# A change to a kernel

A Trainium2 kernel in raw Bass. Each change is traced through the code before it is run; then its result is given, and at the end why.

## The inputs

From the reference program:

~~~python
D_MODEL = 1024
BATCH = 1
SEQ = 512
DEPTH = 1
DEC_BATCH = 8
DEC_SEQ = 4
PAST_LEN = 1024
PAGE_SIZE = 128
GLA_HEADS = 4
GLA_DK = 64
GLA_DV = 128
GLA_GATE_RANK = 16
GLA_TAU = 16.0
GLA_CHUNK = 16
GLA_WIDTH = GLA_HEADS * GLA_DV
NSA_HEADS = 8
NSA_KV_GROUPS = 2
NSA_REP = NSA_HEADS // NSA_KV_GROUPS
NSA_DH = 64
NSA_WIDTH = NSA_HEADS * NSA_DH
KV_WIDTH = NSA_KV_GROUPS * NSA_DH
CMP_STRIDE = 16
CMP_LEN = 2 * CMP_STRIDE
SEL_BLOCK = 64
SEL_PER = SEL_BLOCK // CMP_STRIDE
SEL_TOP_N = 16
WINDOW = 512
Q_BLOCK = 64
D_FF = 2816
CONV_W = 3
RMS_EPS = 1e-6
BIG = 1e30
IN_SIZES = (GLA_HEADS * GLA_DK, GLA_HEADS * GLA_DK, GLA_WIDTH, GLA_GATE_RANK, GLA_WIDTH,
            NSA_WIDTH, KV_WIDTH, KV_WIDTH, KV_WIDTH, KV_WIDTH, KV_WIDTH, KV_WIDTH, 3 * NSA_HEADS)
D_IN = sum(IN_SIZES)
kernel_name = "hymba_gla_nsa_convffn_step"
~~~

The reference program's inputs, by name, type and shape:

~~~text
x_prompt: float32 [1, 512, 1024]
x_sample: float32 [8, 4, 1024]
cache_kv: float32 [1, 80, 128, 4, 2, 64]
cache_win: float32 [1, 8, 512, 2, 2, 64]
state_gla: float32 [1, 8, 4, 64, 128]
state_conv: float32 [1, 8, 2, 2816]
page_table: int32 [8, 8]
c_prompt: float32 [1, 1024]
c_sample: float32 [8, 1024]
norm1: float32 [1, 1024]
norm2: float32 [1, 1024]
w_ada: float32 [1, 1024, 6144]
b_ada: float32 [1, 6144]
w_in: float32 [1, 1024, 2856]
w_gla_a: float32 [1, 16, 256]
b_gla_a: float32 [1, 256]
gla_norm: float32 [1, 512]
q_norm: float32 [1, 64]
kc_norm: float32 [1, 64]
ks_norm: float32 [1, 64]
kw_norm: float32 [1, 64]
w_ck: float32 [1, 32, 64, 64]
w_cv: float32 [1, 32, 64, 64]
nsa_norm: float32 [1, 512]
w_out: float32 [1, 1024, 1024]
w_up: float32 [1, 1024, 2816]
w_gate: float32 [1, 1024, 2816]
conv_w: float32 [1, 3, 2816]
conv_b: float32 [1, 2816]
w_down: float32 [1, 2816, 1024]
~~~

## The kernel

This version passes the check below. Parts that the changes do not touch are left out, as marked.

~~~python
from contextlib import ExitStack
import numpy as np
import concourse.bass as bass
from concourse import mybir
F32 = mybir.dt.float32
I32 = mybir.dt.int32
F32R = mybir.dt.float32r
ALU = mybir.AluOpType
ACT = mybir.ActivationFunctionType
AX = mybir.AxisListType
P = 128
D = 1024
KD = D // P
SEQ = 512
NB = 8
TS = 4
NS = NB * TS
PAIRS = NB // 2
PR = 2 * 8 * TS
TOK = SEQ + NS
HALF = TOK // 2
QT = SEQ // P
TILES = QT + 1
ROWS = [P] * QT + [NS]
PAST = 1024
PAGES = PAST // P
H = 4
DK = 64
# ... lines 29 to 31 left out
G = 2
R = 4
DH = 64
# ... lines 35 to 38 left out
NSEL = PAST // 64
WIN = 512
DF = 2816
FT = DF // P
EPS = 1e-6
BIG = 1e30
SEQS = 1 + NB
TAU = 16.0
# ... lines 47 to 52 stand in the diff
             ("w", C_KC + 512, C_END - C_KC - 512), ("a", 9), ("a", 10), ("a", 11)])
SLOT = KD * 528
PLACE = [0, 1, 2, 3, 0, 1, 0, 1, 0, 0, 0, 1, 0, 0, 1, 0, 1, 0]
# ... lines 56 to 71 left out
def constant_columns():
    at, cols = 0, {}
# ... lines 74 to 80 stand in the diff
CC, CW = constant_columns()
def constants():
    c = np.zeros((P, CW), np.float32)
    def put(name, a):
        a = np.asarray(a, np.float32)
        c[:a.shape[0], CC[name][0]:CC[name][0] + a.shape[1]] = a
    slope = 2.0 ** -np.arange(1, G * R + 1)
# ... lines 88 to 105 left out
    rs, rt = slope[row // TS][:, None], (row % TS)[:, None]
# ... lines 107 to 113 left out
    put("dcbias", rs * (PAST + rt - (CST * np.arange(NCS)[None] + CMP - 1)))
    g = np.arange(PR) // (R * TS)
    put("group", (g[:, None] == g[None]) & (row[:, None] % TS == row[None] % TS))
# ... lines 117 to 122 stand in the diff
    def __init__(self, eng, sem):
        self.eng, self.sem, self.base, self.n, self.i, self.per = eng, sem, 0, 0, None, 0
    def mark(self, ins):
        ins.then_inc(self.sem, 1)
        self.n += 1
    def settle(self):
        at = self.base + self.n
        self.eng.wait_ge(self.sem, at if self.i is None else self.i * self.per + at)
    def link(self, ins):
        self.mark(ins)
        self.settle()
    def enter(self, i, per):
        self.base, self.n, self.i, self.per = self.base + self.n, 0, i, per
    def leave(self, turns):
        assert self.n == self.per, (self.n, self.per)
        self.base, self.n, self.i = self.base + turns * self.per, 0, None
def hybrid_layer(nc, A, out, cst):
    scr_gate = nc.dram_tensor("scr_gate", (2, G * R, TS, 3, PAIRS), F32, kind="Internal").ap()
    scr_o = nc.dram_tensor("scr_o", (NB, G, R, TS, DH), F32, kind="Internal").ap()
    with ExitStack() as ctx:
        def sb(name, shape, dt=F32):
            return ctx.enter_context(nc.sbuf_tensor(name, shape, dt))
        def sem(name):
            return ctx.enter_context(nc.semaphore(name))
        ctx.enter_context(nc.allow_non_contiguous_dma(reason="small gathers of gates and scalars"))
        twin = [ctx.enter_context(nc.psum_tensor(f"bank{n}", [P, 2, 512], F32)) for n in ("01", "23", "47", "56")]
        bank = [twin[n][:, h, :] for n, h in ((0, 0), (0, 1), (1, 0), (1, 1), (2, 0), (3, 0), (3, 1), (2, 1))]
# ... lines 150 to 159 left out
        with ExitStack() as scope:
            feat, ring, z, gr, qk, room = [scope.enter_context(nc.sbuf_tensor(n, sh, F32)) for n, sh in shapes.items()]
        same_place = {n: sb(n + "_r", sh, F32R) for n, sh in shapes.items()}
        qT, kT = qk[:, 0:R, :], qk[:, R:R + 4, :]
        def rounded(ap):
            return bass.AP(tensor=same_place[ap.tensor.name], offset=ap.offset, ap=ap.ap)
        def high_part(ap):
            return rounded(ap).bitcast(F32)
# ... lines 168 to 170 left out
        cols = sb("cols", [P, 74])
# ... lines 172 to 174 left out
        gates = sb("gates", [P, TILES, 24])
        qgain = sb("qgain", [P, 1])
        nss = sb("nss", [P, TILES])
        gss = sb("gss", [P, TILES, H + 1])
        table = sb("table", [1, NB * PAGES], I32)
        x = room[:, 14000:14000 + TILES * D].rearrange("p (t d) -> p t d", d=D)
        def at(a, *shape, rows=P):
            n = 1
            for s in shape:
                n *= s
            v = room[0:rows, a:a + n]
            if len(shape) == 2:
                return v.rearrange("p (a b) -> p a b", b=shape[1])
            if len(shape) == 3:
                return v.rearrange("p (a b c) -> p a b c", b=shape[1], c=shape[2])
            return v
        def const(name, rows=P):
            return cs[0:rows, CC[name][0]:CC[name][1]]
        def spread(ap, n):
            return ap.unsqueeze(len(ap.shape)).to_broadcast(list(ap.shape) + [n])
        def among(ap, n):
            return ap.unsqueeze(1).to_broadcast([ap.shape[0], n] + list(ap.shape[1:]))
# ... lines 197 to 221 left out
        S = at(0, 2, DV)
        att, kdT, kdsT, utmp = at(256, 2, 2, P), at(768, 2, P), at(1024, 2, P, rows=NS), at(1280, DV)
        s0 = at(16560, NB, 2, DV)
# ... lines 225 to 240 stand in the diff
        dsel, dwin = at(7168, PAST + NS, rows=PR), at(8224, WIN + NS, rows=PR)
        dpt = at(8768, 15, PR)
# ... lines 243 to 272 left out
        rstd_ok, xn_ok, xn_t, feat_ok = map(sem, ("rstd_ok", "xn_ok", "xn_t", "feat_ok"))
# ... lines 274 to 278 left out
        la_out, la_ok, lal_ok, lag_ok, b_out, dl_ok, ex_ok, glaq_ok = map(
            sem, ("la_out", "la_ok", "lal_ok", "lag_ok", "b_out", "dl_ok", "ex_ok", "glaq_ok"))
        dec_ok, keyc_ok, att_out, att_ok, o_out, o_ok = map(
            sem, ("dec_ok", "keyc_ok", "att_out", "att_ok", "o_out", "o_ok"))
        ld_s0, vm_ok, sg_out, sg_ok = map(sem, ("ld_s0", "vm_ok", "sg_out", "sg_ok"))
        gla_over, ld_wk, ld_wv = map(sem, ("gla_over", "ld_wk", "ld_wv"))
        bd_zero = [sem("bd_zero_k"), sem("bd_zero_v")]
# ... lines 286 to 295 stand in the diff
        st_o, ld_o = map(sem, ("st_o", "ld_o"))
        mx_act, mx_dve, mx_t, mx_ok = map(sem, ("mx_act", "mx_dve", "mx_t", "mx_ok"))
        gs_ok, init_ok = sem("gs_ok"), sem("init_ok")
        ld_w, ld_u = [[sem(f"ld_{n}{k}") for k in range(2)] for n in "wu"]
        ld_d = [[sem(f"ld_d{k}{h}") for h in range(2)] for k in range(2)]
        w_high_ok, w_split, u_high_ok, u_split, d_high_ok, d_split = map(
            sem, ("w_high_ok", "w_split", "u_high_ok", "u_split", "d_high_ok", "d_split"))
        fh_ok, fl_ok, ah_ok, al_ok = map(sem, ("fh_ok", "fl_ok", "ah_ok", "al_ok"))
        y_ok, res_ok, a_ok = [[sem(f"{n}_ok{k}") for k in range(2)] for n in ("y", "res", "a")]
        y_out, yt_out = map(sem, ("y_out", "yt_out"))
        u_out, cv_ok, cvd_ok, gel_ok = map(sem, ("u_out", "cv_ok", "cvd_ok", "gel_ok"))
# ... lines 307 to 313 stand in the diff
            mine = [u for u in UNITS if u[1] == n]
            done_a, done_u = done_a + (item[0] == "a"), done_u + len(mine)
# ... lines 316 to 328 left out
        def unit_home(unit):
# ... lines 330 to 332 left out
            return {"gqk": gqk[:, j, 0:SEQ], "ga": gaT[:, 0:SEQ], "gr": gr[:, j, 0:SEQ]}[name]
        def piece_home(s, w):
            if w == 6:
# ... lines 336 to 342 stand in the diff
            eng.wait_ge(s, n + (2 if s in PRIMED_TWICE else 1))
        block = ctx.enter_context(nc.Block())
        @block.sync
        def _(sp):
            for s in PRIMED:
                sp.sem_inc(s, 1)
# ... lines 349 to 415 left out
            def load_values(i):
                for s in range(2):
# ... lines 418 to 424 stand in the diff
                        sp.dma_start(vpage[:, s, n * P:(n + 1) * P],
                                     cache[bass.ds(page, 1), :, 384:512].rearrange("a p c -> (a p) c")).then_inc(ld_v, 16)
# ... lines 427 to 439 left out
            with sp.Fori(0, KD // 2) as i:
                for s in range(2):
# ... lines 442 to 444 left out
                    sp.dma_start(slot[:, 0:H, :], w_out[0:H * DV, col].rearrange(
                        "(k p) n -> p k n", p=P)).then_inc(ld_w[s], 16)
                    for g in range(G):
# ... lines 448 to 454 stand in the diff
                for s in range(2):
                    primed(sp, u_split, i * 2 + (s - 1))
                    for j in range(2):
                        sp.dma_start(u_raw[s][:, j * KD * P:(j + 1) * KD * P].rearrange("p (k n) -> p k n", k=KD),
                                     w_ug[j][:, :, bass.ds(i * 2 * P + s * P, P)]).then_inc(ld_u[s], 16)
# ... lines 460 to 493 left out
        def _(pool):
# ... lines 495 to 500 left out
                pool.tensor_scalar(vm[0][:, b, :], z[0:NS, QT, 0:H * DV], const("seqmask", NS)[:, b:b + 1], None,
                                   ALU.mult).then_inc(vm_ok, 1)
# ... lines 503 to 508 left out
            pool.dma_start(out[6].rearrange("l b (p hh) d e -> (l b hh d) p e", p=2), S).then_inc(st_gla, 16)
            pool.wait_ge(gla_over, 1)
            pool.dma_start(out[7].rearrange("l b (p hh) d e -> (l hh d) b p e", p=2), s0).then_inc(st_gla, 16)
# ... lines 512 to 517 stand in the diff
                               gates[b * TS:(b + 1) * TS, QT, :].rearrange("t (j h) -> t j h", j=3)).then_inc(st_gate, 16)
            pool.wait_ge(kv_ok, 1)
            pool.dma_start(kv_p[0, 0].rearrange("(t p) a g d -> p t (a g d)", p=P),
                           z[:, 0:QT, Z_KC:Z_KW]).then_inc(st, 16)
            pool.dma_start(kv_s[0].rearrange("b t a g d -> (b t) (a g d)"), z[0:NS, QT, Z_KC:Z_KW]).then_inc(st, 16)
# ... lines 523 to 557 left out
        def _(pe):
            def flip(dst, src, n=P):
                return pe.transpose(dst, src, ident[0:n, 0:n])
# ... lines 561 to 692 left out
            for h in range(H):
                p, part = h // 2, slice((h % 2) * DK, (h % 2 + 1) * DK)
# ... lines 695 to 703 left out
            for h in range(H):
                p, part = h // 2, slice((h % 2) * DK, (h % 2 + 1) * DK)
# ... lines 706 to 718 left out
            for half in range(2):
# ... lines 720 to 722 left out
                for h in range(H):
                    p, part = h // 2, slice((h % 2) * DK, (h % 2 + 1) * DK)
# ... lines 725 to 776 left out
            for t in range(QT):
# ... lines 778 to 780 left out
                pe.wait_ge(cp_ok, t + 1)
                if t >= 2:
                    pe.wait_ge(cpt_ok, t - 1)
                for g in range(G):
# ... lines 785 to 835 stand in the diff
                    pe.wait_ge(ld_kw, i * 32 + 16 * (s + 1))
                elif w % 3 == 0:
# ... lines 838 to 844 left out
            def sample_turn(i, following):
# ... lines 846 to 853 left out
                for s in range(2):
                    rs, q = slice(s * NS, (s + 1) * NS), qbd[:, s].rearrange("p g r -> p (g r)")
# ... lines 856 to 897 left out
                for s in range(2):
                    rs = slice(s * NS, (s + 1) * NS)
# ... lines 900 to 906 left out
                    pe.matmul(bank[7][rs, P:2 * P], dpt[0:NS, 13, rs], z[0:NS, QT, Z_VW:Z_VW + P], start=False, stop=True)
                    last = pe.matmul(bank[7][rs, 2 * P:3 * P], dpt[0:NCS, 14, rs], dvc[:, s, :], start=True, stop=True)
# ... lines 909 to 926 stand in the diff
            def split_product(dst, high, low, x_high, x_low, first, last):
                pe.matmul(dst, rounded(high), rounded(x_high), start=first, stop=False)
                pe.matmul(dst, rounded(high), rounded(x_low), start=False, stop=False)
                return pe.matmul(dst, rounded(low), rounded(x_high), start=False, stop=last)
            def residual_product(first):
                tiles = FT if first else KD
# ... lines 933 to 981 left out
        def _(act_eng):
            a = act_eng
            steps = Steps(a, act_steps)
            def root(dst, src, scale):
                steps.link(a.activation(dst, src, ACT.Ln, bias=eps[0:src.shape[0]], scale=scale))
                return a.activation(dst, dst, ACT.Exp, scale=-0.5)
# ... lines 988 to 1019 left out
            def decays(step):
# ... lines 1021 to 1023 left out
                for c in range(NCH):
                    n = (c + 1) * CH
                    last = a.activation(decay[u][:, c, 0:n], bT[:, p, t * P:t * P + n], ACT.Exp,
                                        bias=ref[:, p, t, c:c + 1], scale=-1.0)
# ... lines 1028 to 1056 left out
            a.activation(qT[:, :, SEQ:TOK], bank[0][:, 0:R * NS].rearrange("p (r n) -> p r n", r=R), ACT.Copy,
                         scale=qgain[:, 0:1]).then_inc(qT_ok, 1)
            a.activation(silu, gr[:, :, :], ACT.Exp, scale=-1.0).then_inc(mx_act, 1)
            for t in range(TILES):
# ... lines 1061 to 1066 left out
                a.activation(at(1408, 512)[0:m], z[0:m, t, 0:512], ACT.Square).then_inc(mx_act, 1)
            a.wait_ge(gs_ok, TILES)
            root(gss[:, :, 0:H], gss[:, :, 0:H], 1.0 / DV).then_inc(mx_act, 1)
            a.wait_ge(cmp_pe, 4)
            root(krs[:, 0:NCP], bank[6][:, 0:NCP], 1.0 / DH).then_inc(cmp_act, 1)
# ... lines 1072 to 1094 stand in the diff
            def sample_turn(i, following):
                def pieces(lo, hi):
# ... lines 1097 to 1103 left out
                a.activation(pc, pc, ACT.Exp, bias=dsm[:, 0:1], scale=-1.0, accum_out=dsm[:, 1:2]).then_inc(da_act, 1)
                pieces(2, 14)
                primed(a, da_dve, i * 10 + 8)
                a.activation(dsel, dsel, ACT.Exp, bias=dsm[:, 2:3], scale=-1.0, accum_out=dsm[:, 4:5])
# ... lines 1108 to 1113 stand in the diff
                steps.leave(PAIRS - 1)
# ... lines 1115 to 1123 stand in the diff
                    a.dma_start(z[b * TS:(b + 1) * TS, QT, Z_Q:Z_Q + 512].rearrange(
                        "t (r g d) -> t r g d", g=G, d=DH)[:, :, g, :],
                        scr_o[b, g].rearrange("r t d -> t r d")).then_inc(ld_o, 16)
            a.wait_ge(ld_o, 16 * 2 * NB)
# ... lines 1128 to 1140 stand in the diff
                    primed(a, y_out, i * 2 + (s - 1))
                    a.sem_inc(passed, 1)
                    a.activation(rounded(w_high[s]), w_raw[s], ACT.Copy).then_inc(w_high_ok, 1)
            def rounded_up(i, s):
                a.wait_ge(ld_u[s], i * 32 + 32)
                primed(a, u_out, i * 2 + (s - 1))
                a.sem_inc(passed, 1)
                a.activation(rounded(u_high[s]), u_raw[s], ACT.Copy).then_inc(u_high_ok, 1)
            primed(a, res_ok[0], KD)
            primed(a, res_ok[1], KD)
# ... lines 1151 to 1157 stand in the diff
                taps = conv[:, bass.ds(n, 1), :].rearrange("p a c -> p (a c)")
                inp = cin[:, s, :].rearrange("p (b c) -> p b c", c=6)
# ... lines 1160 to 1164 left out
                a.activation(cv[:, s, :], up, ACT.Identity, bias=taps[:, 19:20],
                             scale=taps[:, 18:19]).then_inc(cv_ok, 1)
# ... lines 1167 to 1198 left out
        def _(v):
            steps = Steps(v, dve_steps)
# ... lines 1201 to 1220 left out
            def norm(turn):
                first = 3 * KD * turn
# ... lines 1223 to 1356 left out
            for half in range(2):
                v.wait_ge(sg_out, 4 + half)
                for p in range(2):
                    part = s0[:, 4 * half:4 * half + 4, p, :]
# ... lines 1361 to 1370 left out
            for t in range(TILES):
# ... lines 1372 to 1374 left out
                rs = sq[0:m, t, 0:8].rearrange("p (g r) -> p g r", g=G)
# ... lines 1376 to 1418 left out
            v.wait_ge(mx_act, TILES + 2)
            for t in range(TILES):
# ... lines 1421 to 1438 stand in the diff
                                   op0=ALU.mult, op1=ALU.mult).then_inc(cmp_dve, 1)
            def block_weights(t):
                u = t % 2
                s, mn, rs = csc[u], cmn[:, u, :], crs[:, u, :]
                v.wait_ge(cs_out, t + 1)
                if t >= 2:
                    v.wait_ge(cpt_out, t - 1)
                bias = const("cbias")[:, t * 256:(t + 1) * 256].rearrange("p (h n) -> p h n", n=32)
                for g in range(G):
                    last = v.tensor_tensor(s[:, g * R:(g + 1) * R, :],
                                           bank[u + 2 * g][:, 0:P].rearrange("p (h n) -> p h n", n=32),
                                           bias[:, g * R:(g + 1) * R, :], ALU.add)
                link(last)
                link(v.tensor_reduce(mn, s, AX.X, ALU.min))
# ... lines 1453 to 1510 stand in the diff
                        part = slice(g * DH, (g + 1) * DH)
                        last = v.tensor_copy(qbd[part, s, g].rearrange("p (r t) -> p r t", r=R),
                                             qT[part, :, bass.ds(i * 2 * TS + (SEQ + s * TS), TS)])
                last.then_inc(dq_ok, 1)
            def sample_turn(i, following):
# ... lines 1516 to 1551 left out
                link(v.tensor_tensor(peq, peq, const("block", PR)[:, 1:15], ALU.mult))
                link(v.tensor_reduce(dsm[:, 7:8], peq, AX.X, ALU.max))
                link(v.tensor_scalar(drop, const("block", PR), dsm[:, 7:8], BIG, ALU.is_equal, ALU.mult))
# ... lines 1555 to 1569 left out
                link(v.scalar_tensor_tensor(out=o, in0=bank[7][0:PR, P:2 * P], scalar=dsm[:, 5:6], in1=o,
                                            op0=ALU.mult, op1=ALU.add))
# ... lines 1572 to 1597 stand in the diff
                            ALU.mult).then_inc(mx_ok, 1)
            def residual(first):
                gate = (2 + 3 * first) * KD
                with v.Fori(0, KD // 2) as i:
                    for s in range(2):
# ... lines 1603 to 1615 left out
                        v.tensor_tensor(xp, bank[4 + s][:, :].rearrange("p (t c) -> p t c", t=QT), xp,
                                        ALU.add).then_inc(res_ok[s], 1)
                        xs = x[0:NS, QT, col]
# ... lines 1619 to 1637 stand in the diff
                    n = i * 2 + s
                    up = span[2 * s]
# ... lines 1640 to 1685 left out
~~~

## The check

Each version is built for the chip and then run in the instruction-level simulator with its race detector on. The run must end, and the outputs must be finite and agree with the reference within bounds. A version can fail by a data race, a semaphore race, a deadlock, NaN or inf, wrong values, a read of memory that it has not written, or a refusal by the build. The simulator fills memory that was never written with NaN and refuses most reads of bytes that still belong to an earlier tile.

## Change 1, to the kernel above

~~~diff
--- before.py
+++ after.py
@@ -47,6 +47,7 @@
 C_GQ, C_GV, C_GA, C_GR, C_NQ, C_KC, C_END = 0, 512, 1024, 1040, 1552, 2064, 2856
 Z_GV, Z_Q, Z_KC, Z_VC, Z_KS, Z_VS, Z_KW, Z_VW, Z_NG = 0, 512, 1024, 1152, 1280, 1408, 1536, 1664, 1792
 ZW = Z_NG + 3 * G * R
+PTW = 1664
 STREAM = ([("a", n) for n in range(4)]
           + [("w", 0, 512), ("w", C_GA, 528), ("w", C_GV, 512),
              ("w", C_NQ, 512), ("a", 4), ("a", 5), ("a", 6), ("w", C_KC, 512), ("a", 7), ("a", 8),
@@ -74,7 +75,7 @@
     for name, width in (("ident", P), ("eps", 1), ("dist", SEQ), ("cbias", QT * G * R * 32), ("cmask", QT * 32),
                         ("tri", P), ("tri16", P), ("stri", NS), ("stri16", NS), ("pair", P),
                         ("sbias", PAST), ("nbias", PAIRS * NS), ("wbias", WIN), ("dcbias", NCS + 1),
-                        ("group", PR), ("seqmask", NB), ("block", NSEL), ("slope", G * R)):
+                        ("group", PR), ("seqmask", NB), ("block", NSEL), ("slope", G * R), ("ones", P)):
         cols[name] = (at, at + width)
         at += width
     return cols, at
@@ -117,6 +118,7 @@
     put("seqmask", b[:, None] == np.arange(NB)[None])
     put("block", np.tile(np.arange(NSEL), (P, 1)))
     put("slope", np.tile(slope, (P, 1)))
+    put("ones", np.ones((P, P)))
     put("eps", np.full((P, 1), EPS))
     return c
 class Steps:
@@ -225,16 +227,17 @@
         vm = [at(6048, 4, H * DV, rows=NS), at(9696, 4, H * DV, rows=NS)]
         wga, bga = at(11264, 256, rows=16), at(11520, 256, rows=1)
         wc = [ring[:, kv, 0:CMP * P].rearrange("p (j e) -> p j e", j=CMP) for kv in range(2)]
-        kcn, ksq, krs = at(6656, 32), at(6688, 32), at(6720, 32)
-        vrep, vcr = at(6752, 4, 32), at(8608, G, R * DH)
-        vcr = vcr.rearrange("p g (r d) -> p g r d", r=R)
-        csc = [at(7008 + 256 * n, G * R, 32) for n in range(2)]
-        cpt = [at(7520 + 256 * n, 2, P) for n in range(2)]
-        cmn, crs = at(8032, 2, G * R), at(8048, 2, G * R)
-        qcur, hbias = at(8096, SEQ), at(8608, G, SEQ)
-        sc = [at(9632 + 512 * n, SEQ) for n in range(4)]
-        pt = [at(11680 + 512 * n, SEQ) for n in range(2)]
-        smn, srs, sfac = at(12704, 4), at(12708, 4), at(12712, 4)
+        hb = at(0, 2 * R, SEQ)
+        osq = [hb[:, 2 * r, :] for r in range(R)]
+        pt = [[at(4096 + (2 * n + g) * PTW, PTW) for g in range(G)] for n in range(2)]
+        cpt = at(10752, G, SEQ)
+        kcn, ksq, krs = at(11776, 32), at(11808, 32), at(11840, 32)
+        vrep, vcr = at(11872, 4, 32), at(12000, P)
+        csc = [at(12128 + 256 * n, G * R, 32) for n in range(2)]
+        cmn, crs = at(12640, 2, G * R), at(12656, 2, G * R)
+        smn, srs, sfac = at(12672, 8), at(12680, 8), at(12688, 8)
+        orr = at(13488, SEQ)
+        sc = [z[:, n, Z_Q:Z_Q + SEQ] for n in range(4)] + [feat[:, n, 0:SEQ] for n in range(4)]
         kpage, kwin = at(14000, PAGES, 384), at(17072, 4, P)
         vpage, vwin = at(11416, 2, PAGES * P), at(17584, 2, 4 * P)
         dTc, dTs, dTw = at(0, 2, 2, PAST), at(4096, 2, PAST), at(6144, 2, WIN)
@@ -286,10 +289,12 @@
         st, st_y = sem("st"), sem("st_y")
         st_gla, st_gate = sem("st_gla"), sem("st_gate")
         cmp_pe, cmp_dve, cmp_act = map(sem, ("cmp_pe", "cmp_dve", "cmp_act"))
-        cs_out, cs_ok, ce_ok, cp_ok, cpt_out, cpt_ok, co_out, co_ok = map(
-            sem, ("cs_out", "cs_ok", "ce_ok", "cp_ok", "cpt_out", "cpt_ok", "co_out", "co_ok"))
-        qcur_ok, s_out, s_ok, e_ok, t_out, t_ok, pv_out, pv_ok = map(
-            sem, ("qcur_ok", "s_out", "s_ok", "e_ok", "t_out", "t_ok", "pv_out", "pv_ok"))
+        cs_out, cs_ok, ce_ok, cp_ok, cpt_out, cpt_ok = map(
+            sem, ("cs_out", "cs_ok", "ce_ok", "cp_ok", "cpt_out", "cpt_ok"))
+        hb_free, hb_ok, s_out, s_ok, e_ok, f_ok, t_out, ta_ok, td_ok = map(
+            sem, ("hb_free", "hb_ok", "s_out", "s_ok", "e_ok", "f_ok", "t_out", "ta_ok", "td_ok"))
+        pv_out, op_out, osq_ok, ov_ok, ss_out, orr_ok, mg_t = map(
+            sem, ("pv_out", "op_out", "osq_ok", "ov_ok", "ss_out", "orr_ok", "mg_t"))
         ld_k, ld_kw, v_free, passed = [sem("ld_k0"), sem("ld_k1")], sem("ld_kw"), sem("v_free"), sem("passed")
         ld_v, dt_out, dt_act, dq_ok = map(sem, ("ld_v", "dt_out", "dt_act", "dq_ok"))
         da_pe, da_dve, da_act = map(sem, ("da_pe", "da_dve", "da_act"))
@@ -307,7 +312,15 @@
         ut_t, ut_ok = sem("ut_t"), sem("ut_ok")
         dve_steps, act_steps = sem("dve_steps"), sem("act_steps")
         GD = 16
-        ATT = [(g, br, t) for g in range(G) for br in range(2) for t in range(QT)]
+        ATT = [(r, br, t, g) for r in range(R) for br in range(2) for t in range(QT) for g in range(G)]
+        NU = len(ATT)
+        def copied(u):
+            on_dve = [ATT[n][2] == 0 for n in range(u + 1)]
+            return (td_ok, sum(on_dve)) if on_dve[u] else (ta_ok, u + 1 - sum(on_dve))
+        def pt_home(u):
+            r, br, t, g = ATT[u]
+            first = pt[br][g][:, t * P:(t + 1) * P]
+            return bass.AP(tensor=first.tensor, offset=first.offset, ap=[first.ap[0], [384, t + 1], [1, P]])
         DONE = []
         done_a = done_u = done_s = 0
         for n, item in enumerate(STREAM):
@@ -336,7 +349,7 @@
                 return dTw[:, s, :]
             half = slice((w // 3) * 512, (w // 3 + 1) * 512)
             return dTs[:, s, half] if w % 3 == 2 else dTc[:, w % 3, s, half]
-        PRIMED = [s_ok, t_ok, pv_ok, pv_out, t_out, s_out, dt_out, da_dve, yt_out, v_free,
+        PRIMED = [dt_out, da_dve, yt_out, v_free,
                   *y_ok, *res_ok, *a_ok]
         PRIMED_TWICE = [y_out, u_out, w_split, u_split]
         def primed(eng, s, n):
@@ -418,7 +431,7 @@
                     pages = page_numbers(i, s)
                     if s == 0:
                         if isinstance(i, int):
-                            primed(sp, pv_ok, 64)
+                            sp.wait_ge(pv_out, 2 * R)
                         else:
                             primed(sp, v_free, i)
                     for n, page in enumerate(pages):
@@ -448,7 +461,7 @@
                         sp.dma_start(slot[g * DH:(g + 1) * DH, H:KD, :],
                                      w_out[H * DV + g * R * DH:H * DV + (g + 1) * R * DH, col].rearrange(
                                          "(r d) n -> d r n", d=DH)).then_inc(ld_w[s], 16)
-            sp.wait_ge(mx_t, KD + 1)
+            sp.wait_ge(mx_t, 1)
             sp.wait_ge(st, 16 * 12)
             w_ug = [A[n][0].rearrange("(k p) n -> p k n", p=P) for n in ("w_up", "w_gate")]
             with sp.Fori(0, FT // 2) as i:
@@ -512,6 +525,14 @@
             for kv, n in ((1, -2), (0, -1)):
                 pool.wait_ge(*DONE[n])
                 pool.memset(wc[kv][DH:P, :, 0:DH], 0.0).then_inc(bd_zero[kv], 1)
+            pool.wait_ge(bd_zero[0], 2)
+            pool.wait_ge(bd_zero[1], 2)
+            pool.wait_ge(hb_free, 1)
+            pool.wait_ge(st_gla, 32)
+            for r in range(R):
+                for g in range(G):
+                    pool.tensor_scalar(hb[:, 2 * r + g, :], const("dist"), const("slope")[:, g * R + r:g * R + r + 1], None,
+                                       ALU.mult).then_inc(hb_ok, 1)
             pool.wait_ge(gate_ok, 1)
             for b in range(NB):
                 pool.dma_start(scr_gate[b % 2, :, :, :, b // 2].rearrange("h t j -> t j h"),
@@ -785,51 +806,66 @@
                     last = flip(bank[4 + u][:, g * P:(g + 1) * P],
                                 csc[u][:, g * R:(g + 1) * R, :].rearrange("p a b -> p (a b)"))
                 last.then_inc(cpt_out, 1)
-                pe.wait_ge(cpt_ok, t + 1)
-                if t >= 2:
-                    pe.wait_ge(co_ok, t - 1)
+            pe.wait_ge(cs_ok, QT)
+            pe.wait_ge(cpt_ok, QT)
+            def scores(n):
+                for u in (2 * n, 2 * n + 1):
+                    r, br, t, g = ATT[u]
+                    if u >= 4:
+                        pe.wait_ge(s_ok, u - 3)
+                    pe.matmul(bank[u % 4][:, 0:(t + 1) * P], qT[g * DH:(g + 1) * DH, r, t * P:(t + 1) * P],
+                              kT[g * DH:(g + 1) * DH, 2 + br, 0:(t + 1) * P], start=True, stop=True).then_inc(s_out, 1)
+            def weights(n):
+                for u in (2 * n, 2 * n + 1):
+                    t = ATT[u][2]
+                    pe.wait_ge(f_ok, u + 1)
+                    if u >= 2:
+                        pe.wait_ge(*copied(u - 2))
+                    for k in range(t + 1):
+                        last = flip(bank[4 + u % 2][:, k * P:(k + 1) * P], sc[u % 8][:, k * P:(k + 1) * P])
+                    last.then_inc(t_out, 1)
+            def block_values(r):
+                if r >= 2:
+                    pe.wait_ge(osq_ok, r - 1)
+                    pe.wait_ge(ov_ok, r - 1)
                 for g in range(G):
-                    last = pe.matmul(bank[6 + u][:, g * R * DH:(g + 1) * R * DH], cpt[u][:, g, :], vcr[:, g],
-                                     start=True, stop=True)
-                last.then_inc(co_out, 1)
-            pe.wait_ge(cp_ok, QT)
-            pe.wait_ge(cpt_ok, QT)
-            pe.wait_ge(co_ok, QT)
-            with pe.Fori(0, R) as i:
-                def scores(u):
-                    g, br, t = ATT[u]
-                    primed(pe, s_ok, i * 16 + max(u - 3, 0))
-                    pe.matmul(bank[u % 4][:, 0:(t + 1) * P], qcur[g * DH:(g + 1) * DH, t * P:(t + 1) * P],
-                              kT[g * DH:(g + 1) * DH, 2 + br, 0:(t + 1) * P], start=True, stop=True).then_inc(s_out, 1)
-                def weights(u):
-                    t = ATT[u][2]
-                    pe.wait_ge(e_ok, i * 16 + (u + 1))
-                    primed(pe, t_ok, i * 16 + max(u - 1, 0))
-                    for k in range(t + 1):
-                        last = flip(bank[4 + u % 2][:, k * P:(k + 1) * P], sc[u % 4][:, k * P:(k + 1) * P])
-                    last.then_inc(t_out, 1)
-                def values(u):
-                    g, br, t = ATT[u]
-                    primed(pe, t_ok, i * 16 + (u + 1))
-                    primed(pe, pv_ok, i * 16 + max(u - 1, 0))
-                    v0 = (Z_VS if br == 0 else Z_VW) + g * DH
-                    for k in range(t + 1):
-                        last = pe.matmul(bank[6 + u % 2][:, 0:DH], pt[u % 2][:, k * P:(k + 1) * P],
-                                         z[:, k, v0:v0 + DH], start=(k == 0), stop=(k == t))
-                    last.then_inc(pv_out, 1)
-                pe.wait_ge(qcur_ok, i + 1)
-                scores(0)
-                scores(1)
-                for u in range(16):
-                    if u + 2 < 16:
-                        scores(u + 2)
-                    weights(u)
-                    if u >= 1:
-                        values(u - 1)
-                values(15)
-            primed(pe, s_ok, 64)
-            primed(pe, t_ok, 64)
-            primed(pe, pv_ok, 64)
+                    pe.matmul(bank[6 + r % 2][g * DH:(g + 1) * DH, :], vcr[r * 32:(r + 1) * 32, g * DH:(g + 1) * DH],
+                              cpt[r * 32:(r + 1) * 32, g, :], start=True, stop=False, skip_group_check=True)
+            def values(r, br):
+                u = 16 * r + 8 * br + 7
+                pe.wait_ge(ta_ok, copied(u)[1])
+                pe.wait_ge(*copied(16 * r + 8 * br + 1))
+                v0 = Z_VS if br == 0 else Z_VW
+                for k in range(QT):
+                    for g in range(G):
+                        last = pe.matmul(bank[6 + r % 2][g * DH:(g + 1) * DH, k * P:SEQ],
+                                         z[:, k, v0 + g * DH:v0 + (g + 1) * DH],
+                                         pt[br][g][:, k * 384 + k * P:k * 384 + SEQ],
+                                         start=False, stop=(br == 1 and k == QT - 1), skip_group_check=True)
+                last.then_inc(pv_out, 1)
+            scores(0)
+            scores(1)
+            for n in range(NU // 2):
+                if n + 2 < NU // 2:
+                    scores(n + 2)
+                weights(n)
+                if n % 8 == 0:
+                    block_values(n // 8)
+                if n % 4 == 1 and n >= 4:
+                    values((n // 4 - 1) // 2, (n // 4 - 1) % 2)
+            values(R - 1, 1)
+            pe.wait_ge(osq_ok, R)
+            pe.wait_ge(ta_ok, NU - NU // 4)
+            pe.wait_ge(td_ok, NU // 4)
+            for r in range(R):
+                last = pe.matmul(bank[4][:, :], const("ones"), osq[r], start=(r == 0), stop=(r == R - 1))
+            last.then_inc(ss_out, 1)
+            pe.wait_ge(ov_ok, R)
+            pe.wait_ge(s_ok, NU)
+            for k, n in enumerate((2, 3, 5, 6)):
+                for t in range(QT):
+                    last = flip(bank[n][:, t * P:(t + 1) * P], z[:, t, k * P:(k + 1) * P])
+                last.then_inc(mg_t, 1)
             def piece(i, v):
                 s, w = v // 7, v % 7
                 if w == 6:
@@ -909,18 +945,13 @@
                 last.then_inc(v_free, 1)
             for v in range(14):
                 piece(0, v)
+            pe.wait_ge(orr_ok, 1)
+            pe.wait_ge(mx_ok, H)
             with pe.Fori(0, PAIRS - 1) as i:
                 sample_turn(i, True)
             sample_turn(PAIRS - 1, False)
             primed(pe, da_dve, 10 * PAIRS)
             pe.wait_ge(mx_dve, 1)
-            for k in range(KD):
-                if k >= 7:
-                    pe.wait_ge(mx_ok, k - 6)
-                for t in range(QT):
-                    last = flip(bank[k % 7][:, t * P:(t + 1) * P], z[:, t, k * P:(k + 1) * P])
-                last.then_inc(mx_t, 1)
-            pe.wait_ge(mx_dve, 2)
             for k in range(KD):
                 last = flip(bank[7][:, k * NS:(k + 1) * NS], z[0:NS, QT, k * P:(k + 1) * P], NS)
             last.then_inc(mx_t, 1)
@@ -1072,23 +1103,45 @@
             for t in range(QT):
                 a.wait_ge(cs_ok, t + 1)
                 a.activation(csc[t % 2], csc[t % 2], ACT.Exp).then_inc(ce_ok, 1)
-            a.wait_ge(st_gla, 32)
-            with a.Fori(0, R) as i:
-                def expo(u):
-                    n = (ATT[u][2] + 1) * P
-                    primed(a, s_ok, i * 16 + (u + 1))
-                    primed(a, pv_ok, i * 16 + max(u - 3, 0))
-                    a.activation(sc[u % 4][:, 0:n], sc[u % 4][:, 0:n], ACT.Exp, bias=smn[:, u % 4:u % 4 + 1],
-                                 scale=-1.0, accum_out=srs[:, u % 4:u % 4 + 1]).then_inc(e_ok, 1)
-                expo(0)
-                for u in range(16):
-                    if u + 1 < 16:
-                        expo(u + 1)
-                    n = (ATT[u][2] + 1) * P
-                    primed(a, t_out, i * 16 + (u + 1))
-                    primed(a, pv_out, i * 16 + max(u - 1, 0))
-                    a.activation(pt[u % 2][:, 0:n], bank[4 + u % 2][:, 0:n], ACT.Copy).then_inc(t_ok, 1)
-            primed(a, pv_ok, 64)
+            def expo(n):
+                for u in (2 * n, 2 * n + 1):
+                    w = (ATT[u][2] + 1) * P
+                    a.wait_ge(s_ok, u + 1)
+                    if u >= 8:
+                        a.wait_ge(f_ok, u - 7)
+                    a.activation(sc[u % 8][:, 0:w], sc[u % 8][:, 0:w], ACT.Exp, bias=smn[:, u % 8:u % 8 + 1],
+                                 scale=-1.0, accum_out=srs[:, u % 8:u % 8 + 1]).then_inc(e_ok, 1)
+            def transposed(n):
+                for u in (2 * n, 2 * n + 1):
+                    t = ATT[u][2]
+                    if copied(u)[0] is td_ok:
+                        continue
+                    a.wait_ge(t_out, u + 1)
+                    if u >= 16 and (u % 8) < 4:
+                        a.wait_ge(pv_out, u // 8 - 1)
+                    a.activation(pt_home(u), bank[4 + u % 2][:, 0:(t + 1) * P].rearrange("p (k c) -> p k c", c=P),
+                                 ACT.Copy).then_inc(ta_ok, 1)
+            def out_squares(r):
+                a.wait_ge(pv_out, 2 * r + 2)
+                a.activation(osq[r], bank[6 + r % 2][:, :], ACT.Square).then_inc(osq_ok, 1)
+            expo(0)
+            for n in range(NU // 2):
+                if n + 1 < NU // 2:
+                    expo(n + 1)
+                transposed(n)
+                if n % 8 == 2 and n >= 8:
+                    out_squares(n // 8 - 1)
+            out_squares(R - 1)
+            a.wait_ge(ss_out, 1)
+            root(orr, bank[4][:, :], 1.0 / (G * R * DH)).then_inc(orr_ok, 1)
+            def rounded_features(turn, first, last):
+                ready, n = ((mx_ok, 0), (feat_ok, 10))[turn]
+                for k in range(first, min(last, KD)):
+                    a.wait_ge(ready, n + k + 1)
+                    a.activation(rounded(qk[:, k, 0:SEQ]), feat[:, k, 0:SEQ], ACT.Copy).then_inc(fh_ok, 1)
+                if last > KD:
+                    a.wait_ge(ready, n + KD + 2)
+                    a.activation(rounded(qk[:, :, SEQ:TOK]), feat[:, :, SEQ:TOK], ACT.Copy).then_inc(fh_ok, 1)
             def piece(i, v):
                 primed(a, dt_out, i * 14 + (v + 8))
                 a.activation(piece_home(v // 7, v % 7), bank[v % 2][:, :], ACT.Copy).then_inc(dt_act, 1)
@@ -1108,6 +1161,7 @@
                 a.activation(dwin, dwin, ACT.Exp, bias=dsm[:, 3:4], scale=-1.0, accum_out=dsm[:, 5:6]).then_inc(da_act, 1)
             for v in range(14):
                 piece(0, v)
+            rounded_features(0, 0, KD)
             with a.Fori(0, PAIRS - 1) as i:
                 steps.enter(i, 1)
                 sample_turn(i, True)
@@ -1115,9 +1169,6 @@
             sample_turn(PAIRS - 1, False)
             primed(a, v_free, PAIRS)
             primed(a, da_dve, 10 * PAIRS)
-            for t in range(QT):
-                steps.link(a.activation(at(4608, 512), z[:, t, 512:1024], ACT.Square, accum_out=gss[:, t, H:H + 1]))
-            root(gss[:, 0:QT, H], gss[:, 0:QT, H], 1.0 / (G * R * DH)).then_inc(mx_act, 1)
             a.wait_ge(st_o, GD + 16 * 2 * NB)
             for b in range(NB):
                 for g in range(G):
@@ -1128,13 +1179,7 @@
             steps.link(a.activation(at(4608, 512)[0:NS], z[0:NS, QT, 512:1024], ACT.Square,
                                     accum_out=gss[0:NS, QT, H:H + 1]))
             root(gss[0:NS, QT, H:H + 1], gss[0:NS, QT, H:H + 1], 1.0 / (G * R * DH)).then_inc(mx_act, 1)
-            def rounded_features(turn, ready, n):
-                for k in range(KD):
-                    a.wait_ge(ready, n + k + 1)
-                    a.activation(rounded(qk[:, k, 0:SEQ]), feat[:, k, 0:SEQ], ACT.Copy).then_inc(fh_ok, 1)
-                a.wait_ge(ready, n + KD + 2)
-                a.activation(rounded(qk[:, :, SEQ:TOK]), feat[:, :, SEQ:TOK], ACT.Copy).then_inc(fh_ok, 1)
-            rounded_features(0, mx_ok, 0)
+            rounded_features(0, KD, KD + 1)
             with a.Fori(0, KD // 2) as i:
                 for s in range(2):
                     a.wait_ge(ld_w[s], i * 48 + 48)
@@ -1151,7 +1196,7 @@
             norm_roots(1)
             primed(a, y_out, KD)
             rounded_up(0, 0)
-            rounded_features(1, feat_ok, 10)
+            rounded_features(1, 0, KD + 1)
             def convolution(i, s):
                 n = i * 2 + s
                 up = span[2 * s]
@@ -1421,18 +1466,15 @@
                 m = ROWS[t]
                 og = z[0:m, t, 0:512].rearrange("p (h d) -> p h d", d=DV)
                 last = v.tensor_tensor(og, og, spread(gss[0:m, t, 0:H], DV), ALU.mult)
+            last.then_inc(hb_free, 1)
             v.wait_ge(cmp_pe, 1)
             v.memset(vrep[:, :, NCP:32], 0.0)
             v.tensor_copy(vrep[:, :, 0:NCP], among(bank[5][:, 0:NCP], 4)).then_inc(cmp_dve, 1)
             v.wait_ge(cmp_pe, 2)
             link(v.tensor_copy(kcn[:, 0:NCP], bank[4][:, 0:NCP]))
             v.tensor_tensor(ksq[:, 0:NCP], kcn[:, 0:NCP], kcn[:, 0:NCP], ALU.mult).then_inc(cmp_dve, 1)
-            link(v.memset(vcr, 0.0))
             v.wait_ge(cmp_pe, 3)
-            for r in range(R):
-                part = slice(r * 32, (r + 1) * 32)
-                last = v.tensor_copy(vcr[part, :, r, :], bank[7][part, 0:P].rearrange("p (g d) -> p g d", g=G))
-            last.then_inc(cmp_dve, 1)
+            v.tensor_copy(vcr, bank[7][:, 0:P]).then_inc(cmp_dve, 1)
             v.memset(kcn[:, NCP:32], 0.0)
             v.wait_ge(cmp_act, 1)
             v.scalar_tensor_tensor(out=kcn[:, 0:NCP], in0=kcn[:, 0:NCP], scalar=cols[:, 64:65], in1=krs[:, 0:NCP],
@@ -1453,58 +1495,68 @@
                 v.tensor_tensor(s, spread(mn, 32), s, ALU.subtract).then_inc(cs_ok, 1)
                 v.wait_ge(ce_ok, t + 1)
                 link(v.tensor_reduce(rs, s, AX.X, ALU.add))
-                v.tensor_tensor(s, s, among(const("cmask")[:, t * 32:(t + 1) * 32], G * R), ALU.mult).then_inc(cp_ok, 1)
+                steps.mark(v.tensor_tensor(s, s, among(const("cmask")[:, t * 32:(t + 1) * 32], G * R), ALU.mult))
                 link(v.reciprocal(rs, rs))
                 link(v.tensor_tensor(rs, rs, gates[:, t, 0:G * R], ALU.mult))
+                v.tensor_tensor(s, s, spread(rs, 32), ALU.mult).then_inc(cp_ok, 1)
             block_weights(0)
             for t in range(QT):
-                u = t % 2
-                v.wait_ge(cpt_out, t + 1)
-                v.tensor_copy(cpt[u], bank[4 + u][:, 0:2 * P].rearrange("p (g n) -> p g n", g=2)).then_inc(cpt_ok, 1)
                 if t + 1 < QT:
                     block_weights(t + 1)
-                v.wait_ge(co_out, t + 1)
-                v.tensor_tensor(z[:, t, Z_Q:Z_KC].rearrange("p (r g d) -> p g r d", g=G, r=R),
-                                bank[6 + u][:, :].rearrange("p (g r d) -> p g r d", g=G, r=R),
-                                spread(crs[:, u, :].rearrange("p (g r) -> p g r", g=G), DH), ALU.mult).then_inc(co_ok, 1)
-            v.wait_ge(st_gla, 32)
-            with v.Fori(0, R) as i:
-                steps.enter(i, 16 * 2)
-                primed(v, s_out, i * 16)
-                primed(v, s_ok, i * 16)
-                v.tensor_copy(qcur, qT[:, bass.ds(i, 1), 0:SEQ].rearrange("p a n -> p (a n)"))
-                for g in range(G):
-                    last = v.tensor_scalar(hbias[:, g, :], const("dist"),
-                                           const("slope")[:, bass.ds(i + g * R, 1)], None, ALU.mult)
-                last.then_inc(qcur_ok, 1)
-                v.wait_ge(qcur_ok, i + 1)
-                def biased(u):
-                    g, br, t = ATT[u]
-                    n = (t + 1) * P
-                    primed(v, s_out, i * 16 + (u + 1))
-                    primed(v, t_out, i * 16 + max(u - 3, 0))
-                    v.sem_inc(passed, 1)
-                    v.tensor_tensor_reduce(sc[u % 4][:, 0:n], bank[u % 4][:, 0:n], hbias[:, g, SEQ - n:SEQ], 1.0, 3e38,
-                                           ALU.add, ALU.min, smn[:, u % 4:u % 4 + 1]).then_inc(s_ok, 1)
-                biased(0)
-                biased(1)
-                for u in range(16):
-                    if u + 2 < 16:
-                        biased(u + 2)
-                    g, br, t = ATT[u]
-                    w = u % 4
-                    v.wait_ge(e_ok, i * 16 + (u + 1))
-                    link(v.reciprocal(sfac[:, w:w + 1], srs[:, w:w + 1]))
-                    link(v.tensor_tensor(sfac[:, w:w + 1], sfac[:, w:w + 1],
-                                         gates[:, t, bass.ds(i + ((1 + br) * G * R + g * R), 1)], ALU.mult))
-                    primed(v, pv_out, i * 16 + (u + 1))
-                    o = z[:, t, bass.ds(i * P + (Z_Q + g * DH), DH)]
-                    v.scalar_tensor_tensor(out=o, in0=bank[6 + u % 2][:, 0:DH], scalar=sfac[:, w:w + 1], in1=o,
-                                           op0=ALU.mult, op1=ALU.add).then_inc(pv_ok, 1)
-                steps.leave(R)
+                v.wait_ge(cpt_out, t + 1)
+                v.tensor_copy(cpt[:, :, t * P:(t + 1) * P],
+                              bank[4 + t % 2][:, 0:2 * P].rearrange("p (g n) -> p g n", g=2)).then_inc(cpt_ok, 1)
+            def biased(n):
+                for u in (2 * n, 2 * n + 1):
+                    r, br, t, g = ATT[u]
+                    w = (t + 1) * P
+                    v.wait_ge(s_out, u + 1)
+                    v.wait_ge(hb_ok, 2 * r + g + 1)
+                    if u >= 8:
+                        v.wait_ge(t_out, u - 7)
+                    v.tensor_tensor_reduce(sc[u % 8][:, 0:w], bank[u % 4][:, 0:w], hb[:, 2 * r + g, SEQ - w:SEQ], 1.0, 3e38,
+                                           ALU.add, ALU.min, smn[:, u % 8:u % 8 + 1]).then_inc(s_ok, 1)
+            def gated(n):
+                r, br, t, _ = ATT[2 * n]
+                f = (2 * n) % 8
+                v.wait_ge(e_ok, 2 * n + 2)
+                link(v.reciprocal(sfac[:, f:f + 2], srs[:, f:f + 2]))
+                for u in (2 * n, 2 * n + 1):
+                    g = ATT[u][3]
+                    w, head = (t + 1) * P, (1 + br) * G * R + g * R + r
+                    v.tensor_scalar(sc[u % 8][:, 0:w], sc[u % 8][:, 0:w], sfac[:, u % 8:u % 8 + 1],
+                                    gates[:, t, head:head + 1], ALU.mult, ALU.mult).then_inc(f_ok, 1)
+            def transposed(n):
+                for u in (2 * n, 2 * n + 1):
+                    t = ATT[u][2]
+                    if copied(u)[0] is ta_ok:
+                        continue
+                    v.wait_ge(t_out, u + 1)
+                    if u >= 16:
+                        v.wait_ge(pv_out, u // 8 - 1)
+                    v.tensor_copy(pt_home(u), bank[4 + u % 2][:, 0:(t + 1) * P].rearrange("p (k c) -> p k c", c=P)).then_inc(td_ok, 1)
+            def out_columns(r):
+                v.wait_ge(pv_out, 2 * r + 2)
+                v.tensor_scalar(feat[:, H + r, 0:SEQ], bank[6 + r % 2][:, :], cols[:, 70 + r:71 + r], None,
+                                ALU.mult).then_inc(ov_ok, 1)
+            biased(0)
+            for n in range(NU // 2):
+                if n + 1 < NU // 2:
+                    biased(n + 1)
+                gated(n)
+                transposed(n)
+                if n % 8 == 2 and n >= 8:
+                    out_columns(n // 8 - 1)
+            out_columns(R - 1)
+            for k, n in enumerate((2, 3, 5, 6)):
+                v.wait_ge(mg_t, k + 1)
+                v.tensor_tensor(feat[:, k, 0:SEQ], bank[n][:, :], gr[:, k, 0:SEQ], ALU.mult).then_inc(mx_ok, 1)
+            v.wait_ge(orr_ok, 1)
+            v.wait_ge(ov_ok, R)
+            for r in range(R):
+                v.tensor_tensor(feat[:, H + r, 0:SEQ], feat[:, H + r, 0:SEQ], orr, ALU.mult).then_inc(mx_ok, 1)
             link(v.memset(qbd, 0.0))
             v.wait_ge(st_o, GD)
-            primed(v, pv_ok, 64)
             def queries(i):
                 for s in range(2):
                     for g in range(G):
@@ -1572,26 +1624,26 @@
                 v.scalar_tensor_tensor(out=o, in0=bank[7][0:PR, 2 * P:3 * P],
                                        scalar=mine[:, 0:1].rearrange("p a b -> p (a b)"), in1=o,
                                        op0=ALU.mult, op1=ALU.add).then_inc(da_dve, 1)
+            def feature_rest(turn, first, tiles):
+                for k in range(first, min(tiles, KD)):
+                    v.wait_ge(fh_ok, 9 * turn + k + 1)
+                    v.tensor_tensor(rounded(feat[:, k, 0:SEQ]), feat[:, k, 0:SEQ], high_part(qk[:, k, 0:SEQ]),
+                                    ALU.subtract).then_inc(fl_ok, 1)
+            def sample_rest(turn):
+                v.wait_ge(fh_ok, 9 * turn + 9)
+                v.tensor_tensor(rounded(feat[:, :, SEQ:TOK]), feat[:, :, SEQ:TOK], high_part(qk[:, :, SEQ:TOK]),
+                                ALU.subtract).then_inc(fl_ok, 1)
             queries(0)
+            feature_rest(0, 0, KD)
             with v.Fori(0, PAIRS - 1) as i:
                 steps.enter(i, 18)
                 sample_turn(i, True)
                 steps.leave(PAIRS - 1)
             sample_turn(PAIRS - 1, False)
             v.wait_ge(mx_act, TILES + 3)
-            for t in range(QT):
-                last = v.tensor_scalar(z[:, t, 512:1024], z[:, t, 512:1024], gss[:, t, H:H + 1], None, ALU.mult)
-            last.then_inc(mx_dve, 1)
-            for k in range(KD):
-                v.wait_ge(mx_t, k + 1)
-                if k < H:
-                    v.tensor_tensor(feat[:, k, 0:SEQ], bank[k % 7][:, :], gr[:, k, 0:SEQ], ALU.mult).then_inc(mx_ok, 1)
-                else:
-                    v.tensor_scalar(feat[:, k, 0:SEQ], bank[k % 7][:, :], cols[:, 66 + k:67 + k], None, ALU.mult).then_inc(mx_ok, 1)
-            v.wait_ge(mx_act, TILES + 4)
             v.tensor_scalar(z[0:NS, QT, 512:1024], z[0:NS, QT, 512:1024], gss[0:NS, QT, H:H + 1], None,
                             ALU.mult).then_inc(mx_dve, 1)
-            v.wait_ge(mx_t, KD + 1)
+            v.wait_ge(mx_t, 1)
             tail = bank[7][:, 0:KD * NS].rearrange("p (k n) -> p k n", k=KD)
             v.tensor_tensor(feat[:, 0:H, SEQ:TOK], tail[:, 0:H, :], gr[:, :, SEQ:TOK], ALU.mult).then_inc(mx_ok, 1)
             v.tensor_tensor(feat[:, H:KD, SEQ:TOK], tail[:, H:KD, :], spread(cols[:, 66 + H:66 + KD], NS),
@@ -1619,19 +1671,12 @@
                         v.tensor_tensor(xs, bank[6 + s][0:NS, 0:P], xs, ALU.add).then_inc(res_ok[s], 1)
             v.wait_ge(ld_x, 64)
             v.wait_ge(st, 16 * 12)
-            def feature_rest(turn, tiles):
-                for k in range(tiles):
-                    v.wait_ge(fh_ok, 9 * turn + k + 1)
-                    v.tensor_tensor(rounded(feat[:, k, 0:SEQ]), feat[:, k, 0:SEQ], high_part(qk[:, k, 0:SEQ]),
-                                    ALU.subtract).then_inc(fl_ok, 1)
-                v.wait_ge(fh_ok, 9 * turn + 9)
-                v.tensor_tensor(rounded(feat[:, :, SEQ:TOK]), feat[:, :, SEQ:TOK], high_part(qk[:, :, SEQ:TOK]),
-                                ALU.subtract).then_inc(fl_ok, 1)
-            feature_rest(0, KD)
+            sample_rest(0)
             residual(0)
             norm_rows(1)
             norm(1)
-            feature_rest(1, 5)
+            feature_rest(1, 0, 5)
+            sample_rest(1)
             with v.Fori(0, FT // 2) as i:
                 steps.enter(i, 2 * 2)
                 for s in range(2):
~~~

### Trace

1. The diff in order.
 - `PTW` and the constant `"ones"` (P columns) are added.
 - The room map is redone: `hb` 0–4096, `osq` aliasing `hb`, `pt`, `cpt`, the small tiles, `orr` at 13488. `sc` becomes four `z` query areas plus four `feat` areas.
 - Semaphores are renamed. `ATT` gets 64 units with helpers `copied` and `pt_home`, and six names leave `PRIMED`.
 - sync: `vpage` waits on `pv_out`, and `mx_t` drops to 1.
 - gpsimd: writes `hb`.
 - PE: scores, transposes, block values, values, ones product, early merge into banks 2, 3, 5, 6.
 - ACT and DVE: the matching loops, early feature rounding, reduced tail.

2. Room addresses. `hb` is 8*512 = 4096. `pt` is 4096 + 4*1664 = 10752. `cpt` is 1024, to 11776. `kcn`, `ksq`, `krs`, `vrep`, `vcr`, `csc`, `cmn`, `crs` and the three 8-wide tiles end at 12696. `orr` ends at 14000, where `kpage` begins. No two new tiles overlap except `osq` in `hb`, by design. `vpage` covers 11416–13464 and so lies over `cpt` and the small tiles. Its load waits `pv_out` 8, which follows all 64 transposes, hence all `f_ok` and all reads of `sfac`. `orr` at 13488 is outside it. The earlier owners of 11776–12696 are partly in lines left out.

3. `hb`: is anything still living at 0–4096 when gpsimd writes? It waits `st_gla` 32, covering the store of `S`, and `hb_free`, set after the last scaling of `og` by `gss`. DVE had waited `mx_act` TILES+2, so the ACT scratch at 1408 is finished. Each `biased` waits `hb_ok` 2r+g+1, matching the order of writes. The wait `bd_zero` 2 needs a second increment beyond the printed memset. The other off-diagonal half of `wc` must be zeroed somewhere too, and that line is left out.

4. `pt_home` layout. Block (k,t) sits at 384k+128t. For t=0: 0–128. For t=3: 384, 768, 1152, 1536–1664, exactly PTW. For key tile k, `values` reads 384k+128k to 384k+512, which is blocks t=k..3. All of these are written, and no two coincide: (0,3) ends at 512 and (1,1) starts there.

5. `copied` counts. In each eight, u%8 of 0 and 1 have t=0 and go to DVE; six go to ACT. Totals are 16 and 48, equal to `NU // 4` and `NU - NU // 4`. For group 0, `values(0,0)` waits `ta_ok` 6 and `td_ok` 2. Reuse: u=16 waits `pv_out` 1, u=24 waits 2, u=56 waits 6; each is group q−2 finished. On ACT the wait sits at u%8 = 2 and 3, its first copies of the group, and later copies follow in order.

6. Score slots. `scores` u=4 waits `s_ok` 1, u=63 waits 60, freeing bank u%4. `biased` u=8 waits `t_out` 1, so PE has read `sc[0]`, and that implies `e_ok` and `f_ok` for `smn`. `expo` u=8 waits `f_ok` 1, which protects `srs`. Transposes in bank 4+u%2 wait `copied(u-2)`.
 `feat` 0–3 as scratch is first written after `s_out`, on the engine whose projections read it. Merged features are written there after `mg_t`, behind the last transpose.

7. Can the three queues wait in a ring? PE turn n issues `scores(n+2)`, needing `s_ok` 2n+2, which is `biased(n)`, issued in DVE turn n−1. `gated(n)` needs `e_ok` 2n+2 from `expo(n)`, issued in ACT turn n−1 before its transposed copies. `values(q)` falls at n=4q+5 and needs copies of turn 4q+3. `block_values(2)` at n=16 needs `ov_ok` 1 and `osq_ok` 1 from turn 10, which need `pv_out` 2 from PE turn 9. The last group runs after the loop, then `out_squares(3)` and `out_columns(3)`. No ring appears.

8. Accumulation. `block_values` has start=True on 512 columns for partitions 0–63 and again 64–127. These are separate quadrants, so one does not clear the other's bits. `values` adds onto columns kP:512 with start=False, and all those bits are set. The operands begin at partitions 0, 32, 64, 96 for r, starts the Trainium skill's TensorE page allows. Interleaved transposes use banks 4 and 5. The next round in a bank waits both `osq_ok` and `ov_ok`.

9. Arithmetic. `vrep` transposed gives row r*32+n, column (g,d); `cpt` has row r*32+n per g, so rows meet. The compression weights are multiplied by `rs` with `steps.mark` and later settles between. Output partition g*64+d in `feat[:, H+r]` matches the `w_out` layout, and `cols` 70+r equals the old 66+k at k=4+r. The ones product sums 128 partitions over four r, 512 terms, matching 1/(G*R*DH), and the column gain is left out of `osq` as before.

10. `out_squares(r)` and `out_columns(r)` both read `bank[6 + r % 2]` after only `pv_out` 2r+2. Are they ordered? No line orders them. For r=3 both can be released by the same increment. The Trainium skill's PSUM page says a ScalarE read and a VectorE read of one bank and quadrant together raise a collision on hardware. Both are reads, so no value depends on their order; whether the simulator's detector counts such a pair is not settled by the printed lines. This stays open.

11. `osq` lies over `hb[:, 2r]`. ACT writes after `pv_out` 2r+2, hence after all bias reads of that r. Pieces overwrite it after ACT waited `ss_out`. PE's ones product into bank 4 waits `ta_ok` 48 and `td_ok` 16.

12. Tail. Merge banks 2, 3, 5, 6 wait `s_ok`, the copies, `osq_ok` and `ov_ok`. Before sample turns PE waits `orr_ok` and `mx_ok` H, so banks 4 to 6 are read out. `mx_ok` reaches 8 early and 10 late, and `rounded_features` asks 1–8, then 10. `fh_ok` is 8 then 9. `mx_act` is TILES+3 at the sample root, as DVE expects. `mx_t` is 1 for sync and DVE. `qk` columns 0:512 are rounded after all prompt scores; `queries` uses only columns from SEQ on.

13. Weighing: counts, addresses, layouts and turn order agree. The riskiest new access is the pair of reads of banks 6 and 7 in step 10; its later overwrite is closed by the waits on `osq_ok` and `ov_ok`, and the pair itself changes no data. The forecast is a pass, with a bank conflict as the main alternative.

Verdict before the run: it passes the check (chance of passing: 60 in 100).

### Result

The version failed with a data race.

~~~text
PsumBankConflict: PSUM bank conflict (core 0): Activation READ(bank56) and the earlier DVE READ(bank56) both use PSUM bank 7, partitions 0-31, and nothing orders them: the earlier instruction is DVE instruction #356 and engine Activation is only synchronized with DVE instructions through #355.
Prior Instruction I-6060 : DVE TensorScalarPtr wait:S[pv_out]>=2 out=[dt.float32@feat_set+2176:[[4352, 128], [1, 512]]] in=[dt.float32@bank56_set+512:[[1024, 128], [1, 512]], dt.float32@cols_set+70:[[74, 128], [1, 1]]] op0=AluOpType.mult reverse0=False op1=AluOpType.bypass reverse1=False apply_transpose=False is_tensor_scalar_addr=False is_scalar_tensor_tensor=False is_tensor_tensor_scan=False negate_second_output=False  update:S[ov_ok]++1
Current Instruction I-4814 : ACT Activation wait:S[pv_out]>=2 out=[dt.float32@room_set:[[19120, 128], [1, 512]]] in=[dt.float32@bank56_set+512:[[1024, 128], [1, 512]], 0, 1, 0] func=ActivationFunctionType.Square  update:S[osq_ok]++1
~~~

## Trying a fix

Step 10 found this pair. With r=0 both instructions wait pv_out>=2: DVE #356 reads bank56 at +512, which is `bank[6]`, into feat, and ACT squares the same bank into room. ACT is synchronized only through DVE #355. One `ov_ok` or `osq_ok` edge before the other engine's read would repair it.

~~~diff
--- before.py
+++ after.py
@@ -1124,4 +1124,5 @@
             def out_squares(r):
                 a.wait_ge(pv_out, 2 * r + 2)
+                a.wait_ge(ov_ok, r + 1)
                 a.activation(osq[r], bank[6 + r % 2][:, :], ACT.Square).then_inc(osq_ok, 1)
             expo(0)
~~~

`ov_ok` r+1 puts each square after the DVE read for all four r. No ring forms: `out_columns(r)` needs `gated(n)`, fed by `expo(n)` from ACT's previous turn, and `pv_out` from the PE turn before. DVE alone raises `ov_ok`, in order, so its counts hold. The merge, early rounding and sample tail lie later and may hide another fault; that keeps the chance moderate. Chance of passing: 66 in 100.

The patched version passed the check.

The pass confirms that the missing order was the fault and that the new `ov_ok` wait cures it; nothing later in the run failed, though the patched version was not run on a chip. Given up is any overlap of the two reads. `out_columns` waiting `osq_ok` would serve too. One detail of the forecast is loose: for r=3, `pv_out` 8 comes from `values(R - 1, 1)`, after PE's loop, not from a PE turn.

## Why change 1 failed

The deciding rule is in the Trainium skill's PSUM page: two engines may not use one bank and quadrant at once, two reads included. Before the change only DVE read the prompt's attention products out of PSUM, and ACT squared the result in `z`, in SBUF.

A chip would be exposed too. That page reports a ScalarE read overlapping a VectorE read raising `PSUM_COLLISION` on 20 of 20 executes. This kernel on a chip was not run.

The trace in hindsight. Step 10 found the exact pair, wrote "No line orders them", cited the collision rule, and then excused it: "Both are reads, so no value depends on their order". The cited page denies this: colliding readers mostly get wrong data. Whether the detector counts such a pair was left open; the run counts it.

Every r has the same two waits, and the message reports r=0.

Step 13 repeated the error with "the pair itself changes no data" and offered the waits of the later overwrite as closure. Those waits order PE behind each reader, not the readers with each other. The two printed `pv_out` waits settle the missing order before a run. In its loop neither ACT nor DVE waits on `ov_ok` or `osq_ok`, and PE's waits on them in `block_values(r)` reach only round r-2. For r=0, the latest DVE work that ACT has waited for, through `t_out`, is `gated(10)`, which DVE issues before `out_columns(0)`. The recounted figures in steps 4, 5 and 7 hold.

To carry over. When a change lets ScalarE and VectorE read the same PSUM bank and quadrant, look for an order between the two reads: a wait of one on the other's completion, directly or through a chain of waits. A wait of both on a third engine gives none. Two reads collide just as a read and a write do.
